# A change to a kernel

A Trainium2 kernel in raw Bass. Each change is traced through the code before it is run; then its result is given, and at the end why.

## The inputs

From the reference program:

~~~python
D_MODEL = 2048
BATCH = 1
SEQ = 256
DEPTH = 1
HEAD_DIM = 128
N_HEADS_A = 8
N_HEADS_B = 8
D_A = N_HEADS_A * HEAD_DIM
D_B = N_HEADS_B * HEAD_DIM
D_MIX = D_A + D_B
IDX_HEADS = 16
IDX_DIM = 64
DSA_TOPK_MAX = 256
MOBA_BLOCK = 256
MOBA_TOPK_MAX = 3
DSA_Q_CHUNK = 64
MOBA_Q_CHUNK = 16
RMS_EPS = 1e-6
NEG_INF = -1e30
COL_WIDTHS = [D_A, D_A, D_A, D_A,
              IDX_HEADS * IDX_DIM, IDX_DIM, IDX_HEADS,
              D_B, D_B, D_B, D_B]
D_IN = sum(COL_WIDTHS)
COL_SPLITS = [int(s) for s in np.cumsum(COL_WIDTHS)[:-1]]
D_MIX_2 = D_MODEL
RWKV_HEAD = 64
RWKV_WIDTH = D_MIX_2 // 2
RWKV_HEADS = RWKV_WIDTH // RWKV_HEAD
DECAY_LORA = 64
AAA_LORA = 64
GATE_LORA = 160
GN_EPS = 64e-5
QK_NOPE = 128
QK_ROPE = 64
V_HEAD = 128
MLA_WIDTH = D_MIX_2 - RWKV_WIDTH
MLA_HEADS = MLA_WIDTH // V_HEAD
Q_LORA = 512
KV_LORA = 512
ROPE_THETA = 10000.0
Q_BLOCK = 128
D_FF = 5632
CONV_W = 3
NORM_EPS = 1e-6
NEG_INF_2 = -1e30
D_IN_2 = sum(IN_SPLITS)
def setup_inputs(seed=0):
    out = dict(first_inputs(seed))
    for name, value in second_inputs(seed + 1).items():
        if name != "x":
            out[name + "_2"] = value
    return out
def setup_inputs(seed=0):
    import zlib
    import numpy as np
    out = dict(_drawn_inputs(seed))
    spreads = {}
    factors = {'b_ada': 5.589,
     'g_norm': 4.218,
     'q_norm_a': 8.0,
     'k_norm_a': 8.0,
     'k_norm_idx': 5.782,
     'q_norm_b': 8.0,
     'k_norm_b': 8.0,
     'rwkv_w2_2': 64.0,
     'rwkv_k_k_2': 27.481,
     'rwkv_gn_w_2': 16.184,
     'rwkv_gn_b_2': 45.61,
     'mla_q_norm_g_2': 8.0,
     'mla_kv_norm_g_2': 5.574,
     'ffn_conv_b_2': 27.61,
     'rwkv_k_a_2': 5.085,
     'rwkv_r_k_2': 3.729,
     'ffn_norm_g_2': 7.636}
    for name, (base, spread) in spreads.items():
        noise = np.random.default_rng([zlib.crc32(name.encode()), seed]).standard_normal(out[name].shape)
        drawn = base * np.exp(spread * noise) if base else spread * noise
        out[name] = jnp.asarray(drawn.astype(out[name].dtype))
    for name, factor in factors.items():
        out[name] = (out[name] * factor).astype(out[name].dtype)
    return out
~~~

## The kernel

This version passes the check below. Parts that the changes do not touch are left out, as marked.

~~~python
from contextlib import ExitStack
import numpy as np
import concourse.bass as bass
from concourse import mybir
F32 = mybir.dt.float32
F32R = mybir.dt.float32r
I32 = mybir.dt.int32
ALU = mybir.AluOpType
ACT = mybir.ActivationFunctionType
AX_X = mybir.AxisListType.X
ds = bass.ds
P = 128
L = 256
TT = L // P
D = 2048
KT = D // P
DH = 128
HEADS = 8
D_A = HEADS * DH
IDX_HEADS, IDX_DIM, TOPK = 16, 64, 64
IDX_COL = 4 * D_A
KW_COL = IDX_COL + IDX_HEADS * IDX_DIM
# ... lines 23 to 27 left out
NSLOT = 4
PK = 4
PIECES = KT // PK
CH = 512
RW = 1024
NP_ = 8
N = 64
# ... lines 35 to 59 left out
        for name, rows in names:
# ... lines 61 to 63 left out
GROUP_ROWS = _place()
class Chain:
    def __init__(self, eng, sem):
        self.eng, self.sem, self.n, self.i, self.per = eng, sem, 0, None, 0
# ... lines 68 to 75 left out
    def link(self, ins):
        self.mark(ins)
        self.wait()
# ... lines 79 to 85 left out
        self.sem, self.names, self.at = sem, names, 0
# ... lines 87 to 92 left out
def build(nc, a, out):
    ctx = ExitStack()
    with ctx:
        def sb(name, *shape, dt=F32):
            return ctx.enter_context(nc.sbuf_tensor(name, [P, *shape], dt))
        def sem(name):
            return ctx.enter_context(nc.semaphore(name))
        BANK = [ctx.enter_context(nc.psum_tensor(f"bank{i}", [P, 512], F32)) for i in range(8)]
# ... lines 101 to 104 left out
        X = sb("X", 0, TT, D)
        WR = sb("WR", 4096, NSLOT, PK * CH)
        WL = sb("WL", 4096, NSLOT, PK * CH, dt=F32R)
        WH = sb("WH", 12288, 2, PK * CH, dt=F32R)
        HX = sb("HX", 16384, 2, KT, L, dt=F32R)
        HH, HL = HX[:, 0], HX[:, 1]
        YR = sb("YR", 20480, 8, L)
        cols = sb("cols", 24576, 4 * P)
        ident = sb("ident", 25088, P)
        level0T = sb("level0T", 25216, P)[:]
        small = sb("small", 25344, 512)
# ... lines 116 to 123 left out
        used = [0]
# ... lines 125 to 134 left out
        def col(name, j=0, n=1):
            g, row, _ = VEC[name]
            return cols[:, g * P + row + j:g * P + row + j + n]
        mod = small[:, 0:48]
        cs = small[:, 48:64]
        gs = small[:, 64:80]
# ... lines 141 to 159 left out
        rows = at(16384, 4, P)
# ... lines 161 to 167 left out
        KIT = at(23200, L)
# ... lines 169 to 174 left out
        mod_row = at(4096, CH)
        qsum = at(5120, 2, TT, CH)
        CA = at(4608, KT, 32)
        ada_w = [at(8192 + PK * CH * i, PK * CH) for i in range(4)]
        gate_sum = at(19200, CH)
        xT = at(0, KT, L)
        c_rows = at(16896, P)
# ... lines 182 to 188 stand in the diff
        y_bank = lambda g: BANK[1] if g < 4 else BANK[4 + g % 2]
        RKV = at(0, 24, L)
        HWA, HG0, HG1 = (at(6144 + 256 * i, L) for i in range(3))
        RAW = at(7168, 4, L + 1)
        SH = at(8196, 4, L)
        RK = at(7168, 8, L)
# ... lines 195 to 239 left out
        ST = [at(20992 + 256 * s_, 4, N) for s_ in range(2)]
# ... lines 241 to 260 left out
        AH = sb("AH", 16384, 2, PK, L, dt=F32R)
        AL = sb("AL", 18432, 2, PK, L, dt=F32R)
# ... lines 263 to 265 left out
        HX3 = sb("HX3", 27088 + 11312, 2, KT, L, dt=F32R)
        XN3 = at(16384, TT, D)
        XJ = at(2048, TT, D)
        fg_row = at(20480, D)
        rstd_row3 = at(22576, L)
# ... lines 271 to 276 stand in the diff
        x_in, params_in = sem("x_in"), sem("params_in")
        rows_clear, consts_set = sem("rows_clear"), sem("consts_set")
        pool_chain, dve_chain_s, act_chain_s = sem("pool_chain"), sem("dve_chain"), sem("act_chain")
        colsT_ready, cols_ready = sem("colsT_ready"), sem("cols_ready")
        cs_ready = sem("cs_ready")
        ada_in = [sem(f"ada_in{s}") for s in range(4)]
        ada_done = sem("ada_done")
        mod_ready, mod_cols_ready = sem("mod_ready"), sem("mod_cols_ready")
        gate_ready, gate_took = sem("gate_ready"), sem("gate_took")
        qsum_took = sem("qsum_took")
        ssq_ready, var_ready, rstd_ready, xn_ready = sem("ssq_ready"), sem("var_ready"), sem("rstd_ready"), sem("xn_ready")
        xT_ready, xT_taken = sem("xT_ready"), sem("xT_taken")
        kiT_taken, ki_ready = sem("kiT_taken"), sem("ki_ready")
# ... lines 290 to 297 left out
        row_took, bgate_in, c_in, cT_ready, x_scaled = map(sem, ["row_took", "bgate_in", "c_in", "cT_ready", "x_scaled"])
        x_updated = sem("x_updated")
        stored = sem("stored")
        hi_ready, lo_ready, ht_ready, a_ready, c_wide = map(
            sem, ["hi_ready", "lo_ready", "ht_ready", "a_ready", "c_wide"])
# ... lines 303 to 380 left out
        def attention_dve(dve, own, heads, base, bias, coef, emit, S_sb, beside=lambda h: None):
# ... lines 382 to 406 left out
        PARAMS = [(n, n) for n in VEC if not n.startswith("conv")]
        PARAM_DMAS = len(PARAMS) + 1 + 3 + 1
        def load_params(eng, names):
            for name, _ in names:
# ... lines 411 to 415 left out
                if name == "rwkv_mu_2":
                    for r0, rn, c0, w in ((0, 26, 0, P), (26, 1, 26 * P, 32)):
                        eng.dma_start(rows[row + r0:row + r0 + rn, g, 0:w],
                                      v[c0:c0 + rn * w].rearrange("(a n) -> a n", a=rn)).then_inc(params_in, 16)
                else:
                    eng.dma_start(rows[row:row + r, g, :], v.rearrange("(a n) -> a n", n=P)).then_inc(params_in, 16)
# ... lines 422 to 424 left out
        IN_PIECES = 5
        n_in = 0
        n_br = n_in + 3 * PIECES
# ... lines 428 to 439 left out
        S2, Pr2 = (WR[:, (n_wo2 + 1) % NSLOT, 768 * i:768 * (i + 1)].rearrange("p (h n) -> p h n", h=2) for i in range(2))
        def whole(n):
            return n_gate <= n < n_wo or n_low <= n < n_wo2
        C_WIDTH = (384, 384, 320)
# ... lines 444 to 451 stand in the diff
            if n_wag <= n < n_wag + PIECES:
                return 3 * P
            return CH
        def tiles_of(n):
            return PK
# ... lines 457 to 462 stand in the diff
        SPLIT = [n for n in range(n_end) if not whole(n)]
        def shared(n):
            return n >= n_dn
        def lows_before(n):
            split = [m for m in range(n) if not whole(m)]
            both = sum(shared(m) for m in split)
            return 2 * len(split) - both, both
        def low_part(eng, n, s, more, ready):
            w = (s, width_of(n), tiles_of(n))
            eng.wait_ge(hi_ready, more * 2 + (2 * nth(n) + s + 1))
            eng.tensor_tensor(half(WL, n % NSLOT, *w), half(WR, n % NSLOT, *w), half(WH, nth(n) % 2, *w),
                              ALU.subtract).then_inc(ready, 1)
# ... lines 475 to 490 left out
        def view(tensor, at_slot, width, k=PK):
            return tensor[:, at_slot, :].rearrange("p (k n) -> p k n", k=k)[:, :, 0:width]
        def half(tensor, at_slot, s, width, k):
            return view(tensor, at_slot, width, k)[:, s * k // 2:(s + 1) * k // 2, :]
        @block.sync
        def _(sp):
            def load(n, src, width, k=PK, shift=0):
                if n >= NSLOT or not isinstance(shift, int):
                    sp.wait_ge(piece_done, shift + (n - NSLOT + 1))
                sp.dma_start(view(WR, n % NSLOT, width, k), src).then_inc(piece_in[n % NSLOT], 16)
            def chunk(n, w, c0, width, shift=0):
                for q in range(PIECES):
                    src = w[q * PK * P:(q + 1) * PK * P, ds(c0, width)]
                    load(n + q, src.rearrange("(k p) n -> p k n", p=P), width, shift=shift)
            w_ada, w_in, w_out = a["w_ada"][0], a["w_in"][0], a["w_out"][0]
            def ada_row(n, k, c0):
# ... lines 507 to 526 stand in the diff
                g, row, r = VEC[f"conv{tap}"]
# ... lines 528 to 543 stand in the diff
                chunk(n_br + 8 * PIECES, w_in, B_COL + j * CH, CH, shift=j * PIECES)
            for k in range(KT):
                ada_row(n_gate + k, k, 2 * D)
            with sp.Fori(0, 4) as i:
# ... lines 548 to 550 left out
            for j in range(3):
                chunk(n_c + PIECES * j, w_in2, CQ_COL + sum(C_WIDTH[:j]), C_WIDTH[j])
            with sp.Fori(0, 6) as i:
                chunk(n_rkv, w_in2, i * CH, CH, shift=i * PIECES)
            def low_rank(n, name, p0, r0, r):
                sp.wait_ge(piece_done, n - NSLOT + 1)
                sp.dma_start(WR[p0:p0 + r, n % NSLOT, 0:RW], a[name][0, r0:r0 + r, :]).then_inc(piece_in[n % NSLOT], 16)
# ... lines 558 to 564 left out
            for m, (c, q) in enumerate(WO2_ORDER):
                if m == 1:
                    sp.wait_ge(probsT_ready, 3 * HEADS)
                elif m == 3:
                    sp.wait_ge(y_sum, 1)
                src = a["w_out_2"][0][q * PK * P:(q + 1) * PK * P, c * CH:(c + 1) * CH]
# ... lines 571 to 575 left out
            with sp.Fori(0, FT // PK) as i:
                for c in range(4):
                    src = wd[ds(i * (PK * P), PK * P), c * CH:(c + 1) * CH]
                    load(n_dn + c, src.rearrange("(k p) n -> p k n", p=P), CH, shift=i * PIECES)
            for s in range(2):
                for t in range(TT):
                    sp.wait_ge(fin_ready, TT * s + t + 1)
                    o = slice(s * D // 2, (s + 1) * D // 2)
                    sp.dma_start(out[0, t * P:(t + 1) * P, o], XN3[:, t, o]).then_inc(stored, 16)
            sp.wait_ge(stored, 16 * 2 * TT)
        @block.gpsimd
        def _(pool):
# ... lines 588 to 630 left out
            R_, K_, V_ = RKV[:, 0:8], RKV[:, 8:16], RKV[:, 16:24]
# ... lines 632 to 646 left out
            for f in range(8):
                ins = pool.tensor_scalar(RK[:, f, :], RK[:, f, :], col("rwkv_r_k_2", f), None, ALU.mult)
# ... lines 649 to 712 left out
        def _(pe):
            def highs(n, s, more=0):
                pe.wait_ge(hi_ready, more * 2 + (2 * nth(n) + s + 1))
            def split(n, k, more=0, pk=PK):
                by_pool, by_dve = lows_before(n)
                if k == pk // 2 and shared(n):
                    pe.wait_ge(lo_ready_dve, more + (by_dve + 1))
                elif k % (pk // 2) == 0:
                    pe.wait_ge(lo_ready, more * (1 if shared(n) else 2) + (by_pool + k // (pk // 2) + 1))
# ... lines 722 to 728 left out
            def product(out, stat, mov, start, stop):
                pe.matmul(out, stat[0], mov[0], start=start, stop=False, skip_group_check=True)
                pe.matmul(out, stat[0], mov[1], start=False, stop=False, skip_group_check=True)
                return pe.matmul(out, stat[1], mov[0], start=False, stop=stop, skip_group_check=True)
            def high_product(out, hx, kk, t, w, start):
                o = slice(t * P, (t + 1) * P)
                pe.matmul(out, hx[:, 0, kk, o], w, start=start, stop=False, skip_group_check=True)
                return pe.matmul(out, hx[:, 1, kk, o], w, start=False, stop=False, skip_group_check=True)
            def low_product(out, hx, kk, t, w, stop):
                return pe.matmul(out, hx[:, 0, kk, t * P:(t + 1) * P], w, start=False, stop=stop, skip_group_check=True)
            def used(s, last):
                last.then_inc(half_done if s == 0 else piece_done, 1)
            def tok_chunk(n, pair, width, more=0, begin=lambda kk: None, hx=HX):
                for q in range(PIECES):
                    wh, wl = view(WH, nth(n + q) % 2, width), view(WL, (n + q) % NSLOT, width)
# ... lines 744 to 758 left out
            def feat_chunk(n, pair, width, more=0, begin=lambda kk: None, pk=PK):
                for q in range(KT // pk):
                    wh, wl = view(WH, nth(n + q) % 2, width, pk), view(WL, (n + q) % NSLOT, width, pk)
# ... lines 762 to 771 left out
            def wide_chunk(n, first, width, more=0, begin=lambda kk: None, hx=HX):
                for q in range(PIECES):
                    wh, wl = view(WH, nth(n + q) % 2, width), view(WL, (n + q) % NSLOT, width)
                    for s in range(2):
# ... lines 776 to 785 left out
                        split(n + q, ks[0], more)
                        for k in ks:
                            kk = q * PK + k
                            for f in range(width // P):
                                last = pe.matmul(BANK[(first + f) % 8][:, 0:L], wl[:, k, f * P:(f + 1) * P], hx[:, 0, kk, :],
                                                 start=False, stop=kk == KT - 1, skip_group_check=True)
                        used(s, last)
            def ada_piece(n, k, bank):
                arrived(n)
                for g in range(4):
                    o = slice(32 * g, 32 * g + 32)
                    last = pe.matmul(bank[o, :], CW[:, k, :], WR[:, n % NSLOT, g * CH:(g + 1) * CH], start=k == 0,
# ... lines 798 to 843 stand in the diff
                    pe.wait_ge(xT_taken, 2 * (base + g - 1))
                for f in range(2):
                    for t in range(TT):
                        o = bank[:, f * L + t * P:f * L + (t + 1) * P]
                        x = src[:, t, (2 * g + f) * P:(2 * g + f + 1) * P]
                        last = (pe.matmul(o, x, diag[:, t, :], start=True, stop=True) if scaled else
                                pe.transpose(o, x, ident[:]))
                last.then_inc(xT_ready, 1)
            def all_to_feature(src, kt, first, base):
                for g in range(kt // 2):
                    to_feature(src, g, first, base)
            def taken(ht, *turn):
                def begin(kk):
                    if kk % 2 == 0:
                        if turn and kk // 2 + 2 < 8:
                            turn[0](kk // 2 + 2)
                        pe.wait_ge(ht_ready, ht + kk // 2 + 1)
                return begin
            pe.wait_ge(consts_set, 1)
            pe.wait_ge(c_in, 16)
            pe.transpose(BANK[7][:, 0:KT], c_rows[0:KT, :], ident[0:KT, 0:KT]).then_inc(cT_ready, 1)
            pe.wait_ge(c_wide, 1)
# ... lines 866 to 901 stand in the diff
                for t in range(TT):
                    last = pe.transpose(BANK[4][:, lo * L + t * P:lo * L + (t + 1) * P], KIX[:, t, lo, :], ident[:])
            last.then_inc(kixT_ready, 1)
# ... lines 905 to 934 left out
            for b in range(2):
                for j in range(8):
                    if b == 0 and j < 2:
                        continue
                    pe.wait_ge(act_took, 4 if b == 0 and j == 2 else b * 16 + 6 + 2 * j - 2)
# ... lines 940 to 948 left out
            pe.wait_ge(act_took, ACT_RKV)
            def turn_y(g):
                if g < 4:
                    pe.wait_ge(out_taken, 4 * (g + 1))
                    if g:
                        pe.wait_ge(ht_ready, 8 + g)
                else:
                    if g == 4:
                        pe.wait_ge(out_taken, 4 * HEADS)
                    pe.wait_ge(ht_ready, 8 + g - 1)
# ... lines 959 to 972 left out
            def gate_chunk(g):
                o = slice(32 * g, 32 * g + 1)
# ... lines 975 to 981 stand in the diff
                if kk == 10:
                    gate_chunk(0)
                    gate_chunk(1)
                if kk % 2 == 0:
                    pe.wait_ge(ht_ready, 8 + max(kk // 2 + 1, 4))
# ... lines 987 to 989 left out
            def row_of(bank, q):
                pe.wait_ge(xn_ready, 2 * (q + 1))
# ... lines 992 to 1008 left out
            def last_turns(base, updated, ht):
                def begin(kk):
                    if kk in (4, 6):
                        turn_x(6 + (kk == 6), base, updated)
                    if kk % 2 == 0:
                        pe.wait_ge(ht_ready, ht + kk // 2 + 1)
# ... lines 1015 to 1018 left out
            pe.wait_ge(xT_taken, 2 * 24)
            for j in range(3):
                if j == 2:
                    pe.wait_ge(act_took, ACT_RKV + 2)
# ... lines 1023 to 1049 left out
            for g in range(4):
                if g == 2:
                    pe.wait_ge(xT_taken, 2 * 29)
                for f in range(2):
                    for q in range(2):
                        rows_ = slice(64 * q, 64 * q + 64)
# ... lines 1056 to 1063 left out
            for part, (n, stride) in enumerate(((n_uq, 192), (n_uq + 2, 192), (n_ukv, 256), (n_ukv + 2, 256))):
                c0 = 0 if part < 2 else 4
# ... lines 1066 to 1085 left out
                width = stride - P
# ... lines 1087 to 1250 left out
            def out2_piece(m, begin=lambda kk: None):
                c, q = WO2_ORDER[m]
                n = n_wo2 + m
                wh, wl = view(WH, nth(n) % 2, CH), view(WL, n % NSLOT, CH)
# ... lines 1255 to 1306 left out
            def down(g, first, final, more=0):
                pe.wait_ge(a_ready, more + (g + 1))
                for c in range(4):
# ... lines 1310 to 1312 left out
                    wh, wl = view(WH, nth(n) % 2, CH), view(WL, n % NSLOT, CH)
# ... lines 1314 to 1336 left out
        def _(act):
            own = Chain(act, act_chain_s)
            act.dma_start(c_rows[0:KT, :], a["c"][0].rearrange("(a n) -> a n", n=P)).then_inc(c_in, 16)
            for t in range(TT):
                act.dma_start(X[:, t, :], a["x"][0, t * P:(t + 1) * P, :]).then_inc(x_in, 16)
            def high(n, more=0, first=lambda s: None):
                for s in range(2):
# ... lines 1344 to 1349 stand in the diff
                        else:
                            act.wait_ge(piece_done, more + (SPLIT[nth(n) - 2] + 1))
                    w = (s, width_of(n + more if isinstance(more, int) else n), tiles_of(n))
                    act.activation(half(WH, nth(n) % 2, *w), half(WR, n % NSLOT, *w), ACT.Copy).then_inc(hi_ready, 1)
            def rest_then_next(n, more=0, following=True, rest=True):
                for q in (2, 3, 4, 5)[0 if rest else 2:4 if following else 2]:
                    high(n + q, more)
            def sqrt_of(dst, src):
                return act.activation(dst, src, ACT.Sqrt)
            def read_chunk(n, pair, dsts, func=ACT.Copy, more=0, width=CH, parts=P):
                act.wait_ge(piece_done, more + (n + PIECES))
                for t, dst in enumerate(dsts):
                    act.activation(dst, BANK[2 * pair + t][0:parts, 0:width], func).then_inc(act_took, 1)
            act.wait_ge(cT_ready, 1)
            act.activation(cs, BANK[7][:, 0:KT], ACT.Silu).then_inc(cs_ready, 1)
# ... lines 1365 to 1367 left out
            for t in range(TT):
                act.activation(XN[t], X[:, t, :], ACT.Square, accum_out=ss[:, t:t + 1]).then_inc(ssq_ready, 1)
            act.wait_ge(var_ready, 1)
# ... lines 1371 to 1379 stand in the diff
                    act.wait_ge(xT_ready, base + g + 1)
                    for f in range(2):
                        k = 2 * g + f
                        act.activation(dsts[k], BANK[first + (base + g) % 2][:, f * L:(f + 1) * L], ACT.Copy,
                                       scale=gains[k] if gains else 1.0).then_inc(xT_taken, 1)
            def take_one(hf, g, base, ht, gains):
                act.wait_ge(xT_ready, base + g + 1)
                if g >= 2:
                    act.wait_ge(ht_ready, ht + g - 1)
                for f in range(2):
                    act.activation(hf[:, g % 2, f, :], BANK[4 + (base + g) % 2][:, f * L:(f + 1) * L], ACT.Copy,
                                   scale=gains[2 * g + f]).then_inc(xT_taken, 1)
            def take_split(hf, groups, base, ht, n, gains=None, biases=None):
                for g in range(groups):
                    if g == 6:
                        high(n + 2)
                    act.wait_ge(xT_ready, base + g + 1)
                    if g >= 2:
                        act.wait_ge(ht_ready, ht + g - 1)
                    for f in range(2):
                        k = 2 * g + f
                        src = BANK[4 + (base + g) % 2][:, f * L:(f + 1) * L]
                        if biases:
                            ins = act.activation(hf[:, g % 2, f, :], src, ACT.Identity, bias=biases[k], scale=gains[k])
                        else:
# ... lines 1405 to 1433 stand in the diff
            def head_root(b, j):
                act.wait_ge(head_var, b * 4 + j)
                hr = hrstd[:, 8 * ((j - 1) % 2):8 * ((j - 1) % 2) + 8]
# ... lines 1437 to 1443 left out
                                   BANK[4 + 2 * (c % 2) + g][:, :], ACT.Copy,
                                   scale=qgain[:, ds(b + (0 if c < 2 else 2), 1)]).then_inc(headT_taken, 1)
            act.wait_ge(ki_ready, 1)
# ... lines 1447 to 1453 stand in the diff
            high(n_br + 2 * PIECES)
            take_stage(1)
            head_root(0, 1)
            high(n_br + 2 * PIECES + 1)
# ... lines 1458 to 1467 left out
            for b in range(2):
                more = b * (8 * PIECES)
                for j in range(8):
                    if b == 0 and j < 2:
                        continue
                    n, pair = n_br + PIECES * j, j % 2
# ... lines 1474 to 1496 left out
            act.wait_ge(piece_done, n_gate)
# ... lines 1498 to 1547 left out
            for j in range(3):
                rest_then_next(n_c + PIECES * j)
                act.wait_ge(piece_done, n_c + PIECES * (j + 1))
                for t in range(TT):
                    for (b0, b1), which, (c0, c1) in C_PARTS[j]:
                        dst = KPE[:, t, :] if which == 2 else CQ[:, 2 * which + t, c0:c1]
                        ins = act.activation(dst, BANK[2 * (2, 1, 2)[j] + t][:, b0:b1], ACT.Copy, scale=rstd[:, t:t + 1])
# ... lines 1555 to 1639 left out
            def take_state(m, c):
                for s in range(2):
                    name, c0 = ("P1", "U", "Y")[m - 1], (0, 4 * N, 0)[m - 1]
# ... lines 1643 to 1713 left out
        def _(dve):
# ... lines 1715 to 1718 left out
            def norm_dve(q):
# ... lines 1720 to 1724 left out
                inverse_mean(rstd, ss, D).then_inc(var_ready, 1)
            def make_diag(q):
                dve.wait_ge(rstd_ready, q + 1)
                for t in range(TT):
                    dve.tensor_scalar(diag[:, t, :], ident[:], rstd[:, t:t + 1], None, ALU.mult).then_inc(xn_ready, 1)
            def split_one(hf, g, base, first, hx=HX):
                k = slice(first + 2 * g, first + 2 * g + 2)
                dve.wait_ge(xT_taken, 2 * (base + g + 1))
                own.link(dve.tensor_copy(hx[:, 0, k, :], hf[:, g % 2]))
                dve.tensor_tensor(hx[:, 1, k, :], hf[:, g % 2], hx[:, 0, k, :], ALU.subtract).then_inc(ht_ready, 1)
            def ht_split(hf, groups, base, first):
                for g in range(groups):
                    split_one(hf, g, base, first)
            def spread_c(dst):
                dve.tensor_copy(dst, cs.unsqueeze(2).to_broadcast([P, KT, 32])).then_inc(c_wide, 1)
# ... lines 1740 to 1782 stand in the diff
                own.link(dve.tensor_reduce(kss[:, t:t + 1], square[:, t, 0:IDX_DIM], AX_X, ALU.add))
            inverse_mean(krstd, kss, IDX_DIM).then_inc(ki_var, 1)
            dve.wait_ge(ki_rstd, 1)
# ... lines 1786 to 1791 left out
            def choose_keys():
                for s in range(16):
# ... lines 1794 to 1797 left out
                    for f in range(2):
# ... lines 1799 to 1802 left out
                        else:
                            ins = dve.scalar_tensor_tensor(out=sc, in0=r, scalar=wt, in1=sc, op0=ALU.mult, op1=ALU.add)
                            if f == 1:
                                ins.then_inc(relu_used, 1)
# ... lines 1807 to 1820 left out
                for t, (c0, w) in enumerate(halves):
# ... lines 1822 to 1833 left out
                    own.link(dve.tensor_tensor(gt, gt, causal_dist[:, c0:c0 + w], ALU.add))
            for b in range(2):
                for j in range(4):
                    s = stage[:, j % 2]
                    flat = s.rearrange("p t n -> p (t n)")
# ... lines 1839 to 1845 stand in the diff
                    own.link(dve.tensor_reduce(hs, sq.rearrange("p (g n) -> p g n", n=DH), AX_X, ALU.add))
                    inverse_mean(hr, hs, DH).then_inc(head_var, 1)
                    dve.wait_ge(head_rstd, b * 4 + j + 1)
# ... lines 1849 to 1854 left out
            dve.wait_ge(piece_done, n_gate)
# ... lines 1856 to 1860 left out
            def split_y(g):
                k = slice(2 * g, 2 * g + 2)
                dve.wait_ge(xT_taken, 2 * (8 + g + 1))
                dve.tensor_tensor(HL[:, k, :], y_bank(g)[:, :].rearrange("p (k n) -> p k n", k=2), HH[:, k, :],
                                  ALU.subtract).then_inc(ht_ready, 1)
# ... lines 1866 to 1880 left out
            for c in range(4):
# ... lines 1882 to 1884 left out
                dve.wait_ge(piece_done, n_wo + PIECES * (c + 1))
# ... lines 1886 to 1981 left out
            R_, K_, V_ = RKV[:, 0:8], RKV[:, 8:16], RKV[:, 16:24]
# ... lines 1983 to 1985 left out
            for f in range(8):
                ins = dve.tensor_scalar(KKn[:, f, :], K_[:, f, :], col("rwkv_k_k_2", f), None, ALU.mult)
# ... lines 1988 to 2212 left out
~~~

## The check

Each version is built for the chip and then run in the instruction-level simulator with its race detector on. The run must end, and the outputs must be finite and agree with the reference within bounds. A version can fail by a data race, a semaphore race, a deadlock, NaN or inf, wrong values, a read of memory that it has not written, or a refusal by the build. The simulator fills memory that was never written with NaN and refuses most reads of bytes that still belong to an earlier tile. The race detector takes semaphore waits and drains, with what follows from them, as order. Queue order serves between TensorE's matmuls and transposes, except in the row-tile case below; on another engine it does not order a compute instruction's write after an earlier compute instruction's read, whatever the distance. It also counts as data races, when nothing orders them, two engines on one PSUM bank and 32-partition quadrant, reads included; two matmuls from different row tiles of one tiling mode into one bank and quadrant; and two Pool instructions in which different Q7 cores both read or both write the same 16 partitions, the cores being counted from each operand's start partition. A wait on an engine's compute instruction covers its earlier compute instructions. Most reads of SBUF or PSUM bytes last written under another tensor's name are refused, padding included.

## Change 1, to the kernel above

~~~diff
--- before.py
+++ after.py
@@ -182,7 +182,7 @@
         gate_row = at(22016, D)
         CW = at(24224, KT, 32)
         group_col = ident[:].rearrange("p (g m) -> p g m", m=32)[:, :, 0]
-        half_col = small[:, 400:402]
+        all_col = small[:, 400:402]
         ones = level0T
         wo_tmp = at(10752, 2, CH)
         Y_TURNS = (7, 9, 11, 13)
@@ -271,6 +271,7 @@
         hf4 = at(0, 2, 2, L)
         piece_in = [sem(f"piece_in{s}") for s in range(NSLOT)]
         piece_done = sem("piece_done")
+        second_in = [sem(f"second_in{s}") for s in range(NSLOT)]
         lo_ready_dve = sem("lo_ready_dve")
         half_done = sem("half_done")
         act_took, dve_took = sem("act_took"), sem("dve_took")
@@ -444,8 +445,17 @@
         C_PARTS = [[((0, 384), 0, (0, 384))],
                    [((0, 128), 0, (384, 512)), ((128, 384), 1, (0, 256))],
                    [((0, 256), 1, (256, 512)), ((256, 320), 2, (0, 64))]]
+        KEY_PIECE = 2
+        def pair_at(e, c):
+            return n_in + IN_PIECES * (e // 2) + (e % 2) * (KEY_PIECE + 1) + c
+        def key_at(q):
+            return n_in + IN_PIECES * q + KEY_PIECE
+        def is_pair(n):
+            return n_in <= n < n_in + 4 * IN_PIECES and n % IN_PIECES != KEY_PIECE
+        def pairs_in_slot(n):
+            return sum(m % NSLOT == n % NSLOT and is_pair(m) for m in range(n + 1))
         def width_of(n):
-            if n_in <= n < n_in + 4 * IN_PIECES and n % IN_PIECES == 0:
+            if n_in <= n < n_br and n % IN_PIECES == KEY_PIECE:
                 return P
             if n_c <= n < n_rkv:
                 return C_WIDTH[(n - n_c) // PIECES]
@@ -457,6 +467,7 @@
         def nth(n):
             return n - sum(whole(m) for m in range(n))
         n_end = n_dn + 4 * (FT // PK)
+        TURN_BANK = (4, 5, 6, 7, 1, 4, 5, 6)
         WO2_ORDER = [(c, q) for c in (0, 1, 2) for q in (2, 3)] + [(c, q) for c in (0, 1, 2) for q in (0, 1)] + [
             (3, q) for q in (2, 3, 0, 1)]
         WO2_END = (8, 10, 12, 16)
@@ -507,20 +518,27 @@
                 if n >= NSLOT:
                     sp.wait_ge(piece_done, n - NSLOT + 1)
                 sp.dma_start(WR[:, n % NSLOT, :], w_ada[k * P:(k + 1) * P, c0:c0 + D]).then_inc(piece_in[n % NSLOT], 16)
-            w_mod = w_ada[:, 0:2 * D].rearrange("(i k p) (h c n) -> i c p k h n", k=2, p=P, h=2, c=4)
-            def ada_quarter(m, first, end):
+            w_mod = w_ada[:, 0:2 * D].rearrange("(i k p) (h e n) -> i e h p k n", k=PK, p=P, h=2, e=8)
+            def ada_eighth(e, first=0, end=4):
                 for i in range(first, end):
-                    n = 8 * m + i
+                    n = 4 * e + i
                     if n >= 4:
                         sp.wait_ge(ada_done, n - 3)
-                    for k in range(2):
-                        sp.dma_start(ada_w[n % 4][:, k * 2 * CH:(k + 1) * 2 * CH].rearrange("p (h n) -> p h n", h=2),
-                                     w_mod[i, m, :, k]).then_inc(ada_in[n % 4], 16)
-            def in_piece(q, i):
-                c0, width = ((KW_COL, P), (0, CH), (IDX_COL, CH), (CH, CH), (IDX_COL + CH, CH))[i]
-                src = w_in[q * PK * P:(q + 1) * PK * P, c0:c0 + width]
-                load(n_in + IN_PIECES * q + i, src.rearrange("(k p) n -> p k n", p=P), width)
-            ada_quarter(0, 0, 4)
+                    for h in range(2):
+                        sp.dma_start(ada_w[n % 4][:, h * 2 * CH:(h + 1) * 2 * CH].rearrange("p (k n) -> p k n", k=PK),
+                                     w_mod[i, e, h]).then_inc(ada_in[n % 4], 16)
+            def pair_piece(e, c):
+                n = pair_at(e, c)
+                if n >= NSLOT:
+                    sp.wait_ge(piece_done, n - NSLOT + 1)
+                rows_ = w_in[2 * e * P:2 * (e + 1) * P, :]
+                for s, c0 in enumerate((c * CH, IDX_COL + c * CH)):
+                    sp.dma_start(half(WR, n % NSLOT, s, CH, PK),
+                                 rows_[:, c0:c0 + CH].rearrange("(k p) n -> p k n", p=P)) \
+                        .then_inc((piece_in, second_in)[s][n % NSLOT], 16)
+            def key_piece(q):
+                load(key_at(q), w_in[q * PK * P:(q + 1) * PK * P, KW_COL:KW_COL + P].rearrange("(k p) n -> p k n", p=P), P)
+            ada_eighth(0, 0, 2)
             sp.wait_ge(rows_clear, 1)
             load_params(sp, PARAMS[18:])
             for tap in range(3):
@@ -528,16 +546,14 @@
                 sp.dma_start(rows[row:row + r, g, :],
                               a["ffn_conv_w_2"][0, tap, :].rearrange("(a n) -> a n", n=P)).then_inc(params_in, 16)
             sp.dma_start(kin_g, a["k_norm_idx"][0:1, :].to_broadcast([P, IDX_DIM])).then_inc(params_in, 16)
-            ada_quarter(0, 4, 8)
-            for q in range(4):
-                in_piece(q, 0)
-                in_piece(q, 1)
-                for i, (first, end) in enumerate(((0, 3), (3, 4), (4, 6))):
-                    if q < 3:
-                        ada_quarter(q + 1, first, end)
-                    in_piece(q, 2 + i)
-                if q < 3:
-                    ada_quarter(q + 1, 6, 8)
+            ada_eighth(0, 2, 4)
+            for e in range(8):
+                pair_piece(e, 0)
+                pair_piece(e, 1)
+                if e % 2 == 0:
+                    key_piece(e // 2)
+                if e < 7:
+                    ada_eighth(e + 1)
             with sp.Fori(2, 8) as j:
                 chunk(n_br, w_in, j * CH, CH, shift=j * PIECES)
             with sp.Fori(0, 8) as j:
@@ -798,46 +814,68 @@
                                      stop=k == KT - 1)
                 last.then_inc(piece_done, 1)
             def mod_piece(n):
-                i = n % 8
-                pe.wait_ge(ada_in[n % 4], 32 * (n // 4 + 1))
-                if i == 0 and n >= 8:
-                    pe.wait_ge(mod_ready, n // 8)
-                for g in range(4):
+                e, i = n // 4, n % 4
+                pe.wait_ge(ada_in[n % 4], 32 * (e + 1))
+                if i == 0 and e:
+                    pe.wait_ge(mod_ready, e)
+                w = ada_w[n % 4].rearrange("p (h k n) -> p h k n", h=2, k=PK)
+                for g in range(PK):
                     o = slice(32 * g, 32 * g + 32)
-                    last = pe.matmul(BANK[0][o, :], CA[:, 2 * i + g // 2, :], ada_w[n % 4][:, g * CH:(g + 1) * CH],
-                                     start=i == 0, stop=i == 7)
+                    last = pe.matmul(BANK[0][o, :].rearrange("p (h n) -> p h n", h=2), CA[:, PK * i + g, :], w[:, :, g, :],
+                                     start=i == 0, stop=i == 3)
                 last.then_inc(ada_done, 1)
             def mod_cols(m):
                 pe.wait_ge(row_took, m + 1)
                 for j in range(4):
-                    last = pe.matmul(BANK[0][:, 2 * j:2 * j + 2], mod_row[:, j * P:(j + 1) * P], half_col,
+                    last = pe.matmul(BANK[0][:, 2 * j:2 * j + 2], mod_row[:, j * P:(j + 1) * P], all_col,
                                      start=True, stop=True)
                 last.then_inc(mod_cols_ready, 1)
-            def piece(n, q, token, first, width):
-                if token:
-                    i = (n - n_in) % IN_PIECES
-                    if q == 3 and i == 3:
-                        pe.wait_ge(act_took, 4)
-                    elif q or i == 3:
-                        pe.wait_ge(qsum_took, 4 * q + (2 if i == 3 else 0))
-                wh, wl = view(WH, nth(n) % 2, width), view(WL, n % NSLOT, width)
+            def key_keys(q):
+                n = key_at(q)
+                wh, wl = view(WH, nth(n) % 2, P), view(WL, n % NSLOT, P)
                 for k in range(PK):
                     kk = q * PK + k
                     if kk % 2 == 0:
                         pe.wait_ge(ht_ready, kk // 2 + 1)
                     split(n, k)
-                    if token:
-                        for t in range(TT):
-                            o = slice(t * P, (t + 1) * P)
-                            last = product(BANK[first + t][:, 0:width], (HH[:, kk, o], HL[:, kk, o]),
-                                           (wh[:, k, :], wl[:, k, :]), k == 0, k == PK - 1)
-                    else:
-                        for f in range(width // P):
-                            o = slice(f * P, (f + 1) * P)
-                            last = product(BANK[first + f // 2][:, (f % 2) * L:(f % 2 + 1) * L],
-                                           (wh[:, k, o], wl[:, k, o]), (HH[:, kk, :], HL[:, kk, :]),
-                                           kk == 0 and f % 2 == 0, kk == KT - 1)
+                    last = product(BANK[1][:, 0:L], (wh[:, k, :], wl[:, k, :]), (HH[:, kk, :], HL[:, kk, :]),
+                                   kk == 0, kk == KT - 1)
                     done(k, last)
+            def pair(e, c, between=lambda: None):
+                n = pair_at(e, c)
+                wh, wl = view(WH, nth(n) % 2, CH), view(WL, n % NSLOT, CH)
+                if e == 7 and c:
+                    pe.wait_ge(act_took, 4)
+                elif e or c:
+                    pe.wait_ge(qsum_took, 4 * e + 2 * c)
+                pe.wait_ge(ht_ready, e + 1)
+                highs(n, 0)
+                for k in range(2):
+                    for t in range(TT):
+                        last = high_product(BANK[2 + t][:, :], HX, 2 * e + k, t, wh[:, k, :], k == 0)
+                between()
+                split(n, 0)
+                for k in range(2):
+                    for t in range(TT):
+                        last = low_product(BANK[2 + t][:, :], HX, 2 * e + k, t, wl[:, k, :], k == 1)
+                used(0, last)
+                if e == 0:
+                    pe.wait_ge(xT_taken, 2 * (7, 8)[c])
+                highs(n, 1)
+                feature = lambda f: BANK[4 + 2 * c + f // 2][:, (f % 2) * L:(f % 2 + 1) * L]
+                for k in range(2):
+                    kk = 2 * e + k
+                    for f in range(4):
+                        w = wh[:, 2 + k, f * P:(f + 1) * P]
+                        pe.matmul(feature(f), w, HH[:, kk, :], start=kk == 0 and f % 2 == 0, stop=False, skip_group_check=True)
+                        pe.matmul(feature(f), w, HL[:, kk, :], start=False, stop=False, skip_group_check=True)
+                split(n, PK // 2)
+                for k in range(2):
+                    kk = 2 * e + k
+                    for f in range(4):
+                        last = pe.matmul(feature(f), wl[:, 2 + k, f * P:(f + 1) * P], HH[:, kk, :], start=False,
+                                         stop=kk == KT - 1, skip_group_check=True)
+                used(1, last)
             def to_feature(src, g, first, base, scaled=False):
                 bank = BANK[first + (base + g) % 2]
                 if base + g >= 2:
@@ -866,36 +904,37 @@
             for n in range(4):
                 mod_piece(n)
             def turn_in(g):
-                pe.wait_ge(xn_ready, 2)
-                if g >= 2:
-                    pe.wait_ge(xT_taken, 2 * (g - 1))
+                if g >= 5:
+                    pe.wait_ge(xT_taken, 2 * (g - 4))
                 for f in range(2):
                     for t in range(TT):
-                        last = pe.transpose(BANK[4 + g % 2][:, f * L + t * P:f * L + (t + 1) * P],
+                        last = pe.transpose(BANK[TURN_BANK[g]][:, f * L + t * P:f * L + (t + 1) * P],
                                             XN[t][:, (2 * g + f) * P:(2 * g + f + 1) * P], ident[:])
                 last.then_inc(xT_ready, 1)
-            for n in range(4, 8):
-                turn_in(2 * (n - 4))
-                turn_in(2 * (n - 4) + 1)
-                if n == 7:
-                    pe.wait_ge(params_in, PARAM_DMAS * 16)
-                    for g, r in enumerate(GROUP_ROWS):
-                        last = pe.transpose(BANK[6][:, g * P:g * P + r], rows[0:r, g, :], ident[0:r, 0:r])
-                    last.then_inc(colsT_ready, 1)
-                mod_piece(n)
-            for q in range(4):
-                more = 8 * (q + 1)
-                mod_cols(q)
-                for i, (token, first, width) in enumerate(((False, 1, P), (True, 2, CH), (False, 4, CH), (True, 2, CH), (False, 6, CH))):
-                    if q < 3:
-                        for n in range(*((0, 3), (3, 4), (4, 5), (5, 6), (6, 8))[i]):
-                            mod_piece(more + n)
-                    piece(n_in + IN_PIECES * q + i, q, token, first, width)
-                    if q == 3 and i == 1:
-                        pe.wait_ge(kiT_taken, 1)
-                        for t in range(TT):
-                            last = pe.transpose(BANK[0][:, t * P:t * P + P], KIT[:, t * P:(t + 1) * P], ident[:])
-                        last.then_inc(ki_ready, 1)
+            pe.wait_ge(xn_ready, 2)
+            turn_in(0)
+            turn_in(1)
+            pe.wait_ge(params_in, PARAM_DMAS * 16)
+            for g, r in enumerate(GROUP_ROWS):
+                last = pe.transpose(BANK[3][:, g * P:g * P + r], rows[0:r, g, :], ident[0:r, 0:r])
+            last.then_inc(colsT_ready, 1)
+            mod_cols(0)
+            for g in range(2, 8):
+                turn_in(g)
+            for e in range(8):
+                if e % 2:
+                    key_keys(e // 2)
+                pair(e, 0)
+                if e < 7:
+                    for n in range(4):
+                        mod_piece(4 * (e + 1) + n)
+                    pair(e, 1, lambda: mod_cols(e + 1))
+                else:
+                    pe.wait_ge(kiT_taken, 1)
+                    for t in range(TT):
+                        last = pe.transpose(BANK[0][:, t * P:t * P + P], KIT[:, t * P:(t + 1) * P], ident[:])
+                    last.then_inc(ki_ready, 1)
+                    pair(e, 1)
             pe.wait_ge(act_took, 6)
             pe.wait_ge(kix_ready, 4)
             for lo in range(2):
@@ -975,7 +1014,7 @@
                 if g >= 2:
                     pe.wait_ge(gate_took, g - 1)
                 pe.matmul(BANK[6 + g % 2][:, :], ones[o, :], gate_sum[o, :], start=True, stop=True).then_inc(gate_ready, 1)
-            pe.wait_ge(row_took, 5)
+            pe.wait_ge(row_took, 9)
             def y_turned(kk):
                 if kk in (2, 4, 6, 8):
                     turn_y(kk // 2 + 3)
@@ -1344,6 +1383,8 @@
                     first(s)
                     if s == 0:
                         act.wait_ge(piece_in[n % NSLOT], more * (16 // NSLOT) + 16 * (n // NSLOT + 1))
+                    elif is_pair(n):
+                        act.wait_ge(second_in[n % NSLOT], 16 * pairs_in_slot(n))
                     if nth(n) >= 2 or not isinstance(more, int):
                         if s == 0:
                             act.wait_ge(half_done, more + (nth(n) - 1))
@@ -1371,9 +1412,9 @@
             sqrt_of(rstd, rstd).then_inc(rstd_ready, 1)
             act.wait_ge(rstd_ready, 1)
             act.activation(XN[1], X[:, 1, :], ACT.Copy, scale=rstd[:, 1:2]).then_inc(xn_ready, 1)
-            for g in range(8):
+            def take_in(g):
                 act.wait_ge(xT_ready, g + 1)
-                act.activation(xT[:, 2 * g:2 * g + 2, :].rearrange("p f n -> p (f n)"), BANK[4 + g % 2][:, :],
+                act.activation(xT[:, 2 * g:2 * g + 2, :].rearrange("p f n -> p (f n)"), BANK[TURN_BANK[g]][:, :],
                                ACT.Copy).then_inc(xT_taken, 2)
             def take_feature(dsts, base, gains=None, first=4):
                 for g in range(len(dsts) // 2):
@@ -1405,29 +1446,32 @@
                             ins = act.activation(hf[:, g % 2, f, :], src, ACT.Copy, scale=gains[k] if gains else 1.0)
                         ins.then_inc(xT_taken, 1)
                 high(n + 3)
-            for q in range(4):
-                act.wait_ge(ada_done, 8 * (q + 1))
+            for e in range(8):
+                act.wait_ge(ada_done, 4 * (e + 1))
                 act.activation(mod_row, BANK[0][:, :], ACT.Copy).then_inc(row_took, 1)
-                n = n_in + IN_PIECES * q
-                high(n)
-                act.wait_ge(mod_ready, q + 1)
-                for k in range(4 * q, 4 * q + 4):
+                if e == 0:
+                    take_in(0)
+                    take_in(1)
+                act.wait_ge(mod_ready, e + 1)
+                for k in range(2 * e, 2 * e + 2):
                     act.activation(xT[:, k, :], xT[:, k, :], ACT.Identity, bias=mod[:, k:k + 1],
                                    scale=gs[:, k:k + 1]).then_inc(x_scaled, 1)
-                high(n + 1)
-                if q == 3:
-                    act.wait_ge(piece_done, n + 1)
+                high(pair_at(e, 0))
+                if e == 0:
+                    for g in range(2, 8):
+                        take_in(g)
+                if e == 7:
+                    act.wait_ge(piece_done, key_at(3) + 1)
                     act.activation(KIT, BANK[1][:, 0:L], ACT.Copy).then_inc(kiT_taken, 1)
-                high(n + 2)
-                high(n + 3)
-                if q < 3:
-                    high(n + 4)
+                high(pair_at(e, 1))
+                if e % 2 == 0:
+                    high(key_at(e // 2))
             def take_stage(i):
-                act.wait_ge(piece_done, n_in + 3 * IN_PIECES + 2 * i + 2)
+                act.wait_ge(half_done, nth(pair_at(7, i)) + 1)
                 for t in range(TT):
                     act.activation(stage[:, i, t, :], BANK[2 + t][:, :], ACT.Copy).then_inc(act_took, 1)
             def take_queries(j):
-                act.wait_ge(piece_done, n_in + 3 * IN_PIECES + 2 * j + 3)
+                act.wait_ge(piece_done, pair_at(7, j) + 1)
                 for t in range(TT):
                     act.activation(QI[:, 4 * j + 2 * t:4 * j + 2 * t + 2, :].rearrange("p a n -> p (a n)"),
                                    BANK[4 + 2 * j + t][:, :], ACT.Copy).then_inc(act_took, 1)
@@ -1447,7 +1491,6 @@
             for t in range(TT):
                 act.activation(KI[:, t, :], BANK[0][:, t * P:t * P + KW], ACT.Copy).then_inc(act_took, 1)
             take_stage(0)
-            high(n_in + 4 * IN_PIECES - 1)
             take_queries(0)
             act.wait_ge(ki_var, 1)
             sqrt_of(krstd, krstd).then_inc(ki_rstd, 1)
@@ -1740,43 +1783,50 @@
             dve.wait_ge(consts_set, 1)
             dve.wait_ge(cs_ready, 1)
             spread_c(CA)
-            own.link(dve.tensor_tensor(half_col, group_col[:, 0:2], group_col[:, 2:4], ALU.add))
+            own.link(dve.tensor_reduce(all_col[:, 0:1], group_col, AX_X, ALU.add))
+            own.link(dve.tensor_copy(all_col[:, 1:2], all_col[:, 0:1]))
             norm_dve(0)
             dve.wait_ge(rstd_ready, 1)
             dve.tensor_scalar(XN[0], X[:, 0, :], rstd[:, 0:1], None, ALU.mult).then_inc(xn_ready, 1)
             dve.wait_ge(colsT_ready, 1)
             for g, r in enumerate(GROUP_ROWS):
-                last = dve.tensor_copy(cols[:, g * P:g * P + r], BANK[6][:, g * P:g * P + r])
+                last = dve.tensor_copy(cols[:, g * P:g * P + r], BANK[3][:, g * P:g * P + r])
             last.then_inc(cols_ready, 1)
             dve.wait_ge(cols_ready, 1)
+            two_rows = lambda v: v.rearrange("p (h k) -> p h k", h=2)
+            def columns(e):
+                o = slice(2 * e, 2 * e + 2)
+                dve.wait_ge(mod_cols_ready, e + 1)
+                own.link(dve.tensor_tensor(two_rows(mod[:, 0:2 * KT])[:, :, o],
+                                           BANK[0][:, 0:8].rearrange("p (h j two) -> p h j two", h=2, two=2)[:, :, :, 0],
+                                           two_rows(col("b_ada", 0, 2 * KT))[:, :, o], ALU.add))
+                dve.scalar_tensor_tensor(out=gs[:, o], in0=mod[:, KT + 2 * e:KT + 2 * e + 2], scalar=1.0,
+                                         in1=col("g_norm", 2 * e, 2), op0=ALU.add, op1=ALU.mult).then_inc(mod_ready, 1)
+            def scaled_split(g):
+                k = slice(2 * g, 2 * g + 2)
+                dve.wait_ge(x_scaled, 2 * (g + 1))
+                own.link(dve.tensor_copy(HH[:, k, :], xT[:, k, :]))
+                dve.tensor_tensor(HL[:, k, :], xT[:, k, :], HH[:, k, :], ALU.subtract).then_inc(ht_ready, 1)
+            def sum_up(e, c):
+                dve.wait_ge(half_done, nth(pair_at(e, c)) + 1)
+                if e:
+                    dve.wait_ge(qsum_took, 4 * (e - 1) + 2 * c + 2)
+                for t in range(TT):
+                    if e == 0:
+                        ins = dve.tensor_copy(qsum[:, c, t, :], BANK[2 + t][:, :])
+                    else:
+                        ins = dve.tensor_tensor(qsum[:, c, t, :], qsum[:, c, t, :], BANK[2 + t][:, :], ALU.add)
+                    ins.then_inc(qsum_took, 1)
+            columns(0)
             for b in range(2):
                 own.mark(dve.tensor_scalar(qgain[:, b:b + 1], col(("q_norm_a", "q_norm_b")[b]), float(DH) ** -0.5, None, ALU.mult))
                 own.mark(dve.tensor_copy(qgain[:, 2 + b:3 + b], col(("k_norm_a", "k_norm_b")[b])))
-            two_rows = lambda v: v.rearrange("p (h k) -> p h k", h=2)
-            for q in range(4):
-                o = slice(4 * q, 4 * q + 4)
-                dve.wait_ge(mod_cols_ready, q + 1)
-                own.link(dve.tensor_tensor(two_rows(mod[:, 0:2 * KT])[:, :, o],
-                                           BANK[0][:, 0:8].rearrange("p (j h) -> p h j", h=2),
-                                           two_rows(col("b_ada", 0, 2 * KT))[:, :, o], ALU.add))
-                dve.scalar_tensor_tensor(out=gs[:, o], in0=mod[:, KT + 4 * q:KT + 4 * q + 4], scalar=1.0,
-                                         in1=col("g_norm", 4 * q, 4), op0=ALU.add, op1=ALU.mult).then_inc(mod_ready, 1)
-                for g in (2 * q, 2 * q + 1):
-                    k = slice(2 * g, 2 * g + 2)
-                    dve.wait_ge(x_scaled, 2 * (g + 1))
-                    own.link(dve.tensor_copy(HH[:, k, :], xT[:, k, :]))
-                    dve.tensor_tensor(HL[:, k, :], xT[:, k, :], HH[:, k, :], ALU.subtract).then_inc(ht_ready, 1)
-                if q < 3:
-                    if q:
-                        dve.wait_ge(qsum_took, 4 * q)
-                    for i in range(2):
-                        dve.wait_ge(piece_done, n_in + IN_PIECES * q + 2 * i + 2)
-                        for t in range(TT):
-                            if q == 0:
-                                ins = dve.tensor_copy(qsum[:, i, t, :], BANK[2 + t][:, :])
-                            else:
-                                ins = dve.tensor_tensor(qsum[:, i, t, :], qsum[:, i, t, :], BANK[2 + t][:, :], ALU.add)
-                            ins.then_inc(qsum_took, 1)
+            scaled_split(0)
+            for e in range(7):
+                sum_up(e, 0)
+                columns(e + 1)
+                sum_up(e, 1)
+                scaled_split(e + 1)
             dve.wait_ge(act_took, 2)
             for t in range(TT):
                 own.link(dve.tensor_tensor(square[:, t, 0:IDX_DIM], KI[:, t, 0:IDX_DIM], KI[:, t, 0:IDX_DIM], ALU.mult))
@@ -1839,7 +1889,7 @@
                     sq = square.rearrange("p t n -> p (t n)")
                     dve.wait_ge(act_took, 4 * (j + 1) if b == 0 and j < 2 else b * 16 + 6 + 2 * (j + 1))
                     if b == 0 and j < 2:
-                        dve.wait_ge(qsum_took, 12)
+                        dve.wait_ge(qsum_took, 28)
                         own.link(dve.tensor_tensor(flat, flat, qsum[:, j].rearrange("p t n -> p (t n)"), ALU.add))
                     own.link(dve.tensor_tensor(sq, flat, flat, ALU.mult))
                     hs, hr = hss[:, 8 * (j % 2):8 * (j % 2) + 8], hrstd[:, 8 * (j % 2):8 * (j % 2) + 8]
~~~

### Trace

1. Hunks in order.
- `half_col` becomes `all_col`, `small[:, 400:402]`.
- New semaphores `second_in[0..3]`.
- New `pair_at`, `key_at`, `is_pair`, `pairs_in_slot`; `width_of` gets a new bound and residue.
- `TURN_BANK` = banks 4,5,6,7,1,4,5,6.
- Sync queue: `ada_eighth`, `pair_piece`, `key_piece` replace `ada_quarter` and `in_piece`.
- Tensor queue: `mod_piece`, `mod_cols`, `key_keys`, `pair`, `turn_in` and the main loop; banks 0 to 7, `row_took` 9.
- Scalar queue: a `second_in` wait in `high`, `take_in`, a loop over eight e, `take_stage`, `take_queries`, one `high` removed.
- Vector queue: the `all_col` reduce, bank 3 for the parameters, `columns`, `scaled_split`, `sum_up`, `qsum_took` 28.

2. `all_col`: `group_col` is `ident` at columns 0,32,64,96, shape [P,4]. The reduce puts 1 at partitions 0,32,64,96, and a linked copy fills the second column. The first reader, `mod_cols(0)`, follows `pe.wait_ge(xn_ready, 2)`. One of those two increments is the Vector write of `XN[0]`, issued after both links, so the bytes are written and ordered.

3. Modulation shapes. `w_mod` splits 4096 columns as h=2, e=8, n=256, and rows as i=4, k=4. `w_mod[i, e, h]` is [128,4,256], 1024 elements, which matches the destination. `mod_piece` multiplies `CA[:, 4*i+g]` with `w[:, :, g, :]`, [128,2,256], into 512 columns of one quadrant of bank 0. The four quadrants hold partial sums that `all_col` adds. In `columns`, `(h j two)` gives [P,2,2], that is columns 2e and 2e+1 of both halves. Each `ada_in` slot gets two DMAs, 32 per turn, and the wait is `32 * (e + 1)`. Reuse waits for `ada_done` n-3, which is piece n-4.

4. Does bank 0 collide? `mod_piece(4(e+1))` waits for `mod_ready` e+1, which follows the Vector read. `mod_cols(e+1)` waits for `row_took` e+2, which follows the Scalar read. `mod_row` is rewritten only after four later `ada_done` increments, which stand behind the previous `mod_cols`. These hold.

5. Turn banks. Turns 5, 6, 7 wait for `xT_taken` 2, 4, 6, the reads of turns 0, 1, 2 in banks 4, 5, 6. `pair(0,0)` waits for 14 before banks 4 and 5, whose last turns are 5 and 6. `pair(0,1)` waits for 16 before banks 6 and 7. Bank 1 (turn 4) is covered by 14 before `key_keys(0)`. Bank 3, read for `cols`, is covered by `ht_ready` 1.

6. Could the first trip lock? Scalar copies `mod_row` after `ada_done` 4 and takes turns 0 and 1. Tensor runs `mod_cols(0)`, Vector gives `mod_ready` 1, and Scalar scales, runs `high(0)`, then takes turns 2 to 7. Turn 7 waits only for take 2. Then `high(1)` and `high(2)` follow; `high(2)` needs `half_done` 1 and `piece_done` 1, both from `pair(0,0)`. `row_took` 2 then frees `mod_cols(1)` inside `pair(0,1)`. The trip ends.

7. Middle trip, e=3: `key_keys(1)` (n=7) needs `ht_ready` 4, from `scaled_split(3)` after `sum_up(2,1)`, which needs only the first half of `pair(2,1)`. `high(9)` needs `half_done` 8, the first half of n=7. Sync's piece 9 waits for `piece_done` 6. No cycle.

8. Last trip: `pair(7,0)` waits for `qsum_took` 28, and seven trips give 28. The KI transposes reach bank 0 after `ht_ready` 8, hence after `columns(7)`. `pair(7,1)` waits for `act_took` 4, from the KI copies and `take_stage(0)`, which needs `half_done` 19 from n=18. This is free of a lock too.

9. Accumulation in `pair`: banks 2 and 3 start at k=0 of each piece. In a feature bank f=0 starts with the clearing flag and f=1 finds its bits clear and overwrites. By the Trainium skill's PSUM page a first matmul clears bits over the bank, not data, so this order is right.

10. DMA counts: every piece adds 16 to its slot's `piece_in`; pairs add 16 to `second_in`. For n=8, slot 0, pairs 0, 4 and 8 give 48, and `pairs_in_slot(8)` is 3. Consistent.

11. Now `width_of`. The new line is `if n_in <= n < n_br and n % IN_PIECES == KEY_PIECE: return P`. The printed constants are `n_in = 0` and `n_br = n_in + 3 * PIECES` with `PIECES` = 16/4 = 4, so `n_br` is 12. The input pieces run to 4*5 = 20; `chunk(n_br, ..., shift=j * PIECES)` starts at j=2, which is 20, and confirms it. The old bound was `n_in + 4 * IN_PIECES` = 20. Key pieces are 2, 7, 12, 17. So 2 and 7 get width 128, while 12 and 17 miss the test, and the closing `return CH` gives 512.

12. Is the wider split harmless? `key_piece(2)` loads with an explicit P: only columns 0:128 of each k in slot 0 are written as `WR`. `high(12)` reads `half(WR, 0, s, 512, 4)`, columns 0:512. Columns 128:512 hold whatever piece 8 left there. `key_keys` uses only 0:128, so the values that count would be right and no DMA is in flight on the rest.

13. Whose name is on that rest? `WR = sb("WR", 4096, NSLOT, PK * CH)` and `WL = sb("WL", 4096, NSLOT, PK * CH, dt=F32R)` give one address and one size, the number being an address as in `AH` at 16384 over `HX`. Therefore `low_part` for piece 8 (a pair, width 512), writing `half(WL, 0, ...)` from `half(WR, 0, ...)`, leaves all of slot 0 last written under `WL`. `high(12)` comes after `half_done` 11, and piece 8's PE work needed those lows. The DMA for 12 renews only columns 0:128 as `WR`. The Scalar read of `WR` columns 128:512 therefore touches bytes last written under another tensor's name, which the check refuses. The helper's definition with the address is left out, but no other reading fits the calls.

14. Correction to step 12: the read is harmless in value but not allowed. Piece 17 in slot 1 repeats it after pair 13.

15. Remaining places. `XN`'s location is left out, so whether the earlier `scaled_split(0)` can meet its last transposes cannot be seen. `row_took` 9 is eight plus one later increment. `take_queries` banks 4+2j+t match `feature`.

16. Weighing: synchronisation and arithmetic hold where printed. The certain fault on every schedule is `high(12)`, reading 384 columns per k of `WR` still owned by `WL`. The forecast is a refused read of another tensor's data, before any output exists.

Verdict before the run: it reads memory that it has not written, or goes out of bounds (chance of passing: 4 in 100).

### Result

The version failed with a data race.

~~~text
RaceCondition: Single-core race (core 0)
READ(arena_61) without proper synchronization with prior op WRITE(arena_61) which is Activation instruction #29, but this READ is only synchronized with Activation instructions through #28.
Prior Instruction I-10080 : ACT Activation out=[dt.float32@arena_61_set:[[25600, 128], [1, 512]]] in=[dt.float32@bank4_set:[[512, 128], [1, 512]], 0, 1, 0] func=ActivationFunctionType.Copy  update:S[xT_taken]+=2
Current Instruction I-10084 : ACT Activation wait:S[mod_ready]>=1 out=[dt.float32@arena_61_set:[[25600, 128], [1, 256]]] in=[dt.float32@arena_61_set:[[25600, 128], [1, 256]], dt.float32@small_58_set:[[512, 128], [1, 1]], dt.float32@small_58_set+64:[[512, 128], [1, 1]], 0] func=ActivationFunctionType.Identity  update:S[x_scaled]++1
~~~

## Trying a fix

The message names two Scalar instructions: I-10080, `take_in(0)`, is the prior write of `xT[:, 0:2, :]` (Activation #29, `xT_taken` += 2); I-10084 is the in-place scaling of `xT[:, 0, :]`, waiting only for `mod_ready` 1 and ordered only through #28. The change moved turns 0 and 1 after the `mod_row` copy. `mod_ready` 1 comes from `mod_cols(0)` and `columns(0)`, and neither waits for `xT_taken`. Formerly `turn_in(3)` waited for takes 0 and 1 before the last `mod_piece`. A repair can make Scalar wait for its own take e: `xT_taken` 2(e+1), placed at the scaling so that it serves every trip. Steps 11 to 14 found a separate slip in `width_of`: pieces 12 and 17 need width `P`, so the bound returns to 20.

~~~diff
--- before.py
+++ after.py
@@ -456,5 +456,5 @@
             return sum(m % NSLOT == n % NSLOT and is_pair(m) for m in range(n + 1))
         def width_of(n):
-            if n_in <= n < n_br and n % IN_PIECES == KEY_PIECE:
+            if n_in <= n < n_in + 4 * IN_PIECES and n % IN_PIECES == KEY_PIECE:
                 return P
             if n_c <= n < n_rkv:
@@ -1453,4 +1453,5 @@
                     take_in(0)
                     take_in(1)
+                act.wait_ge(xT_taken, 2 * (e + 1))
                 act.wait_ge(mod_ready, e + 1)
                 for k in range(2 * e, 2 * e + 2):
~~~

Take e adds its two counts before trip e's scaling on the same queue, so the wait is reachable, covers both feature rows and cannot lock. No count changes. The bound makes the conversions of pieces 12 and 17 read just the 128 columns loaded. What remains is the place of `XN`, which is left out: if it overlaps `HX`, `scaled_split(0)` may race with turns 2 to 7. Other left-out reuse could also show a hidden fault, but passing is more likely. Chance of passing: 79 in 100.

The patched version passed the check.

The run confirms that the two lines together pass; it was not on a chip. The wait cures the race and keeps the change. Only trip 0 needs it: from e = 1, `mod_ready` already follows every take. No run tested the `width_of` hunk alone, so a refusal there is not proven. The try's "moved turns 0 and 1 after the `mod_row` copy" is false: Scalar's takes moved, as `take_in(0)` and `take_in(1)`.

## Why change 1 failed

The deciding rule comes from the message and the check: a Scalar read needs a wait or a drain that covers the engine's own earlier write of those bytes. The Trainium skill's VectorE page likewise gives a same-engine read-after-write as needing a semaphore.

In the kernel before the change all eight takes preceded the `mod_row` copy on the Scalar queue, so `mod_ready` 1, which descends from `row_took` 1, covered them.

Harm on a chip is unclear. The stale reads that page reports are between consecutive instructions, and there one intervening Vector instruction removed them. Here `take_in(1)` lies between; the Tensor and Vector round trip starts from the earlier `mod_row` copy and may overlap the takes. The runs shown do not settle whether the scaling would read stale bytes on a chip.

The trace in hindsight. Step 6 missed the fault. It recited the exact order: "Scalar copies `mod_row` after `ada_done` 4 and takes turns 0 and 1", then "Scalar scales". It tested only for a lock and did not ask what makes the take visible to the scaling. Following `mod_ready` 1 back to the copy that precedes the take would have exposed the gap. Step 16's "synchronisation and arithmetic hold where printed" is false for the same reason.

Steps 11 to 14 found a separate error. Their count stands: with `n_br` at 12, pieces 12 and 17 get width 512. The patched version restores `n_in + 4 * IN_PIECES`, so it does not have this error. Whether the checker would refuse `high(12)` was not run, because the race in the e = 0 trip is met earlier. Calling it the first failure was wrong.

To carry over. When a loop is reordered so that a copy carrying a handshake moves ahead of other writes on its engine, trace each later same-engine read back through its semaphore chain and check that the chain starts at that write or at a later compute instruction of that engine, or that another wait or drain covers the write.
